# A change to a kernel

A Trainium2 kernel in raw Bass. Each change is traced through the code before it is run; then its result is given, and at the end why.

## The inputs

From the reference program:

~~~python
D_MODEL = 1024
BATCH = 1
SEQ = 128
DEPTH = 1
DEC_BATCH = 1
DEC_SEQ = 512
PAST_LEN = 128
GRID_W = 64
MLSTM_WIDTH = 1024
MLSTM_HEADS = 4
MLSTM_HEAD_DIM = MLSTM_WIDTH // MLSTM_HEADS
MLSTM_CHUNK = 64
S5_WIDTH = 512
S5_GROUP = 16
S5_GROUPS = S5_WIDTH // S5_GROUP
S5_STATE = 64
N_EXPERTS = 16
EXPERT_FF = 1536
CAPACITY_FACTOR = 2
N_DIRS = 2
N_MOD = 6
EPS = 1e-6
IN_SPLITS = [MLSTM_WIDTH, 2 * MLSTM_WIDTH, 3 * MLSTM_WIDTH, 4 * MLSTM_WIDTH,
             4 * MLSTM_WIDTH + 4 * MLSTM_HEADS,
             4 * MLSTM_WIDTH + 4 * MLSTM_HEADS + S5_WIDTH,
             4 * MLSTM_WIDTH + 4 * MLSTM_HEADS + S5_WIDTH + D_MODEL]
IN_COLS = 4 * MLSTM_WIDTH + 4 * MLSTM_HEADS + S5_WIDTH + 2 * D_MODEL
kernel_name = "hybrid_mlstm_s5_ec_diffusion_step"
~~~

The reference program's inputs, by name, type and shape:

~~~text
x_prompt: float32 [1, 128, 1024]
x_sample: float32 [1, 512, 1024]
state_mlstm_C: float32 [1, 1, 2, 4, 256, 256]
state_mlstm_n: float32 [1, 1, 2, 4, 256]
state_mlstm_m: float32 [1, 1, 2, 4]
state_s5_re: float32 [1, 1, 2, 32, 64]
state_s5_im: float32 [1, 1, 2, 32, 64]
c: float32 [1, 1024]
c_ctx: float32 [1024]
w_ada: float32 [1, 1024, 6144]
b_ada: float32 [1, 6144]
norm_mix: float32 [1, 1024]
norm_ffn: float32 [1, 1024]
w_in: float32 [1, 1024, 6672]
b_gate: float32 [1, 4, 4]
head_norm: float32 [1, 4, 256]
s5_a_re: float32 [1, 2, 32, 64]
s5_a_im: float32 [1, 2, 32, 64]
s5_log_dt: float32 [1, 2, 32]
s5_b_re: float32 [1, 32, 64, 16]
s5_b_im: float32 [1, 32, 64, 16]
s5_c_re: float32 [1, 2, 32, 16, 64]
s5_c_im: float32 [1, 2, 32, 16, 64]
s5_d: float32 [1, 512]
w_glu: float32 [1, 512, 512]
b_glu: float32 [1, 512]
w_pA: float32 [1, 1024, 1024]
w_pB: float32 [1, 512, 1024]
w_out: float32 [1, 1024, 1024]
w_router: float32 [1, 1024, 16]
b_router: float32 [1, 16]
w_e1: float32 [1, 16, 1024, 1536]
w_e3: float32 [1, 16, 1024, 1536]
w_e2: float32 [1, 16, 1536, 1024]
norm_final: float32 [1024]
~~~

## The kernel

This version passes the check below. Parts that the changes do not touch are left out, as marked.

~~~python
from contextlib import ExitStack
import numpy as np
import concourse.bass as bass
from concourse import mybir
F32 = mybir.dt.float32
F32R = mybir.dt.float32r
U32 = mybir.dt.uint32
I32 = mybir.dt.int32
ALU = mybir.AluOpType
ACT = mybir.ActivationFunctionType
AX = mybir.AxisListType
P = 128
D = 1024
# ... lines 14 to 19 stand in the diff
SW, GC, GN, SP_ = 512, 16, 32, 64
L = 8
JL, JC = LAT // L, CTX // L
J = JL + JC
NS_ = (JL + 1) + (JC + 1)
QG = 8
NQ = GN // QG
E, FF = 16, 1536
CAPL, CAPC = 2 * LAT // E, 2 * CTX // E
# ... lines 29 to 32 left out
EPS = 1e-6
# ... lines 34 to 43 left out
class Chain:
    def __init__(self, eng, sem):
        self.eng, self.sem, self.n = eng, sem, 0
    def __call__(self, ins):
        self.n += 1
        ins.then_inc(self.sem, 1)
        self.eng.wait_ge(self.sem, self.n)
def program(nc, ar, out):
    with ExitStack() as ctx:
        def sb(name, shape, dt=F32, stack=None):
            return (stack or ctx).enter_context(nc.sbuf_tensor(name, shape, dt))
        sems = {}
        def sem(name):
            if name not in sems:
                sems[name] = ctx.enter_context(nc.semaphore(name))
            return sems[name]
# ... lines 60 to 65 left out
        PS = [ctx.enter_context(nc.psum_tensor(f"bank{i}", [P, 512], F32)) for i in range(8)]
# ... lines 67 to 69 left out
        meanw = sb("meanw", [P, P])
        modT = sb("modT", [P, 48, 2])
        gain = sb("gain", [P, 2, KD, 2])
        xT = sb("xT", [P, KD, TOK])
        rsb = sb("rsb", [P, TOK])
        sq = sb("sq", [P, 2, TOK])
        gpar = sb("gpar", [H, 6])
        wr = sb("wr", [P, KD, E])
        hT = sb("hT", [P, KD, TOK])
        acts = ctx.enter_context(ExitStack())
        W = sb("W", [P, NSLOT, 4096], F32, acts)
        hbT = sb("hbT", [P, 4, TOK], F32, acts)
# ... lines 82 to 87 left out
        w_out = ar["w_out"][0].rearrange("(k p) n -> p k n", p=P)
# ... lines 89 to 96 left out
        CH_A = len(plan)
        for c in range(4, 12):
            ada_piece(c, 1)
        CH_H = len(plan)
        def piece(parts, freed_by, value):
            plan.append((parts, freed_by, value, (1 + len(plan) - CH_H) % NSLOT))
        for h in range(H):
            o = h * DH
            piece([(8, 0, w_in[:, :, C_Q + o:C_Q + o + DH]), (8, DH, w_in[:, :, C_K + o:C_K + o + DH])],
# ... lines 106 to 121 stand in the diff
            landed.append(per_slot[slot])
            before.append(last_in[slot])
            last_in[slot] = c
        issued = [0]
        def wslot(c, kt=8):
            return W[:, plan[c][3], 0:kt * 512].rearrange("p (k n) -> p k n", k=kt)
        def load_weights(eng, upto):
            while issued[0] < min(upto, len(plan)):
                c = issued[0]
                if before[c] is not None:
                    eng.wait_ge(sem(plan[before[c]][1]), plan[before[c]][2])
                for kt, at, src in plan[c][0]:
                    n = src.shape[2]
                    eng.dma_start(wslot(c, kt)[:, :, at:at + n], src).then_inc(sem(f"ring{plan[c][3]}"), 16)
                issued[0] += 1
        def have_weights(eng, c):
            eng.wait_ge(sem(f"ring{plan[c][3]}"), landed[c])
        def ada_at(c):
            return c if c < 4 else CH_A + c - 4
        def pe_ada(pe, c, bank):
            have_weights(pe, ada_at(c))
            for k in range(KD):
                mm = pe.matmul(PS[bank][0:2, :], cs[:, k, :], wslot(ada_at(c))[:, k, :], start=(k == 0), stop=(k == 7))
            mm.then_inc(sem("ada_done"), 1)
            pe.wait_ge(sem("ada_row"), c + 1)
            for n in range(4):
                mm = pe.transpose(PS[bank][:, 2 * n:2 * n + 2], adar[:, c % 2, n * P:(n + 1) * P], ident[0:2, 0:2])
            mm.then_inc(sem("ada_turned"), 1)
        def act_ada(act, c, bank):
            act.wait_ge(sem("ada_done"), c + 1)
            act.activation(adar[:, c % 2, :], PS[bank][0:2, :], ACT.Copy).then_inc(sem("ada_row"), 1)
        def dve_ada(dve, c, bank):
            dve.wait_ge(sem("ada_turned"), c + 1)
            dve.tensor_tensor(modT[:, 4 * c:4 * c + 4, :], PS[bank][:, 0:8].rearrange("p (n s) -> p n s", s=2),
                              bc(par[:, PC_BADA + 4 * c:PC_BADA + 4 * c + 4].unsqueeze(2), [P, 4, 2]),
                              ALU.add).then_inc(sem("mod_in"), 1)
        def dve_gain(dve, n, pc):
            return dve.scalar_tensor_tensor(gain[:, n], modT[:, 24 * n + 8:24 * n + 16, :], 1.0,
                                            bc(par[:, pc:pc + 8].unsqueeze(2), [P, KD, 2]), ALU.add, ALU.mult)
        def pe_mean_square(pe, n):
            for k in range(KD):
                pe.wait_ge(sem("squares"), 8 * n + k + 1)
                pe.matmul(PS[6][:, 0:LAT], meanw[:], sq[:, k % 2, 0:LAT], start=(k == 0), stop=(k == 7))
                pe.matmul(PS[7][:, 0:CTX], meanw[:], sq[:, k % 2, LAT:TOK], start=(k == 0),
                          stop=(k == 7)).then_inc(sem("squares_summed"), 1)
        def act_square(act, n, k):
            if k >= 2:
                act.wait_ge(sem("squares_summed"), 8 * n + k - 1)
            act.activation(sq[:, k % 2, :], xT[:, k, :], ACT.Square).then_inc(sem("squares"), 1)
        def dve_inverse_mean(dve, v, n, tmp):
            dve.wait_ge(sem("squares_summed"), 8 * n + 8)
            v(dve.tensor_scalar(tmp[:, 0:LAT], PS[6][:, 0:LAT], EPS, None, ALU.add))
            v(dve.tensor_scalar(tmp[:, LAT:TOK], PS[7][:, 0:CTX], EPS, None, ALU.add))
            dve.reciprocal(tmp[:], tmp[:]).then_inc(sem("inverse_mean"), 1)
        def act_rms(act, n, tmp):
            act.wait_ge(sem("inverse_mean"), n + 1)
            act.activation(rsb[:], tmp[:], ACT.Sqrt).then_inc(sem("rms"), 1)
        def dve_normalise(dve, n):
            dve.wait_ge(sem("rms"), n + 1)
            for k in range(KD):
                if k >= 2:
                    dve.wait_ge(sem("modulated"), 8 * n + k - 1)
                dve.tensor_tensor(sq[:, k % 2, :], xT[:, k, :], rsb[:], ALU.mult).then_inc(sem("normalised"), 1)
        def act_modulate(act, n, dst):
            for k in range(KD):
# ... lines 187 to 189 left out
                act.activation(dst[:, k, 0:LAT], sq[:, k % 2, 0:LAT], ACT.Identity,
                               scale=gain[:, n, k, 0:1], bias=modT[:, 24 * n + k, 0:1])
                act.activation(dst[:, k, LAT:TOK], sq[:, k % 2, LAT:TOK], ACT.Identity,
                               scale=gain[:, n, k, 1:2],
                               bias=modT[:, 24 * n + k, 1:2]).then_inc(sem("modulated"), 1)
# ... lines 195 to 204 left out
        CA = sb("CA", [P, 2, QG, L + 1, GC], F32, s5)
# ... lines 206 to 210 left out
        with ExitStack() as st:
# ... lines 212 to 214 left out
            tmp = sb("tmp", [P, TOK], F32, st)
# ... lines 216 to 220 left out
            def _(sp):
# ... lines 222 to 226 left out
                sp.dma_start(xT[:], ar["xT"]).then_inc(sem("x_in"), 16)
# ... lines 228 to 238 left out
            def _(pool):
                pool.memset(meanw[:], 1.0 / D).then_inc(sem("meanw_set"), 1)
# ... lines 241 to 244 left out
                wr = bc(t5[:, 7, :].unsqueeze(2), [P, GN, GC])
                wi = bc(t5[:, 8, :].unsqueeze(2), [P, GN, GC])
                pool.tensor_tensor(tb[:, 0], s5bc[:, 0], wr, ALU.mult)
                p(pool.tensor_tensor(tb[:, 1], s5bc[:, 1], wi, ALU.mult))
                p(pool.tensor_tensor(bb[:, 0], tb[:, 0], tb[:, 1], ALU.subtract))
                pool.tensor_tensor(tb[:, 0], s5bc[:, 0], wi, ALU.mult)
                p(pool.tensor_tensor(tb[:, 1], s5bc[:, 1], wr, ALU.mult))
                p(pool.tensor_tensor(bb[:, 1], tb[:, 0], tb[:, 1], ALU.add))
# ... lines 253 to 257 left out
            def _(act):
# ... lines 259 to 275 left out
                act_rms(act, 0, tmp)
                act_ada(act, 2, 0)
                act_ada(act, 3, 1)
                act_modulate(act, 0, hT)
# ... lines 280 to 285 left out
                pe.wait_ge(sem("meanw_set"), 1)
# ... lines 287 to 291 left out
            def _(dve):
# ... lines 293 to 299 left out
                v(dve.tensor_scalar(t5[:, 7, :], t5[:, 6, :], float(1 / (2 * np.pi)), MAGIC, ALU.mult, ALU.add))
                v(dve.tensor_scalar(t5[:, 7, :], t5[:, 7, :], MAGIC, None, ALU.subtract))
# ... lines 302 to 304 left out
                for cc in (c1, c2, c3):
                    v(dve.scalar_tensor_tensor(t5[:, 6, :], t5[:, 7, :], -cc, t5[:, 6, :], ALU.mult, ALU.add))
# ... lines 307 to 311 left out
                v(dve.tensor_scalar(ph[:, 0, :], t5[:, 7, :], -2.0, 1.0, ALU.mult, ALU.add))
# ... lines 313 to 317 left out
                def cmul(dr, di, ar_, ai_, br_, bi_, t):
# ... lines 319 to 322 left out
                    dve.tensor_tensor(dr, t[0], t[1], ALU.subtract)
# ... lines 324 to 333 left out
                F, B = slice(0, SP_), slice(SP_, P)
# ... lines 335 to 353 left out
                for k in range(KD):
                    dve.tensor_tensor(xT[:, k, 0:LAT], xT[:, k, 0:LAT], posT[:, k], ALU.add).then_inc(sem("x_pos"), 1)
# ... lines 356 to 364 left out
        def pool_coefficients(pool, q):
# ... lines 366 to 379 left out
            pool.tensor_tensor(ci, ta, tb_, ALU.add).then_inc(sem("cb_ready"), 1)
# ... lines 381 to 396 left out
        with ExitStack() as st:
            g16 = sb("g16", [16, TOK], F32, st)
            G = W[0:H, 2, 0:4 * TOK].rearrange("h (g t) -> h g t", g=4)
# ... lines 400 to 402 left out
            R = zC[:].rearrange("p a b -> p (a b)")[0:H, 0:6 * TOK].rearrange("h (x t) -> h x t", x=6)
# ... lines 404 to 409 left out
            def _(sp):
                sp.wait_ge(sem("gates_copied"), 2)
                for g in range(4):
                    sp.dma_start(G[:, g, :], g16[H * g:H * g + H, :]).then_inc(sem("gates_turned"), 16)
# ... lines 414 to 452 left out
            def _(act):
# ... lines 454 to 457 left out
                def out_u(m):
# ... lines 459 to 463 left out
                    act.activation(dst[:, JL:J, :], PS[4 + m % 2][:, 0:CTX].rearrange("p (j i) -> p j i", i=L),
                                   ACT.Copy).then_inc(sem("u_copied"), 1)
# ... lines 466 to 468 left out
                for d in range(2):
                    act.activation(R[:, 2 + d, 0:LAT], Mx[:, d, 0:LAT], ACT.Exp, scale=-1.0, bias=gpar[:, 4 + d:5 + d])
                    ins = act.activation(R[:, 4 + d, :], cum[:, d, :], ACT.Exp, scale=-1.0)
                ins.then_inc(sem("rows_ready"), 1)
# ... lines 473 to 509 left out
        with ExitStack() as st:
# ... lines 511 to 521 left out
            F, B = slice(0, SP_), slice(SP_, P)
# ... lines 523 to 542 left out
            def _(pe):
# ... lines 544 to 562 left out
                def lags(q):
# ... lines 564 to 568 left out
                    for g in range(QG):
                        n = 4 * q + g // 2
                        bank = 6 + n % 2
# ... lines 572 to 607 left out
            def _(act):
                def turned_coefficients(q):
                    for b in range(4):
                        act.wait_ge(sem("cb_turned"), 4 * q + b + 1)
                        act.activation(CT[:, b // 2, 4 * (b % 2):4 * (b % 2) + 4, :].rearrange("p g j -> p (g j)"),
                                       PS[2 + b][:], ACT.Copy).then_inc(sem("ct_copied"), 1)
                def additions(q):
                    if q:
                        act.wait_ge(sem("xp_copied"), q)
                    for r in range(2):
                        for b in range(2):
                            act.wait_ge(sem("s5_v_done"), 4 * q + 2 * r + b + 1)
                            src = PS[2 + 2 * r + b][:, 0:4 * J].rearrange("p (g j) -> p g j", g=4)
# ... lines 621 to 624 left out
                            act.activation(V[B, r, gg, JL + 2:NS_], src[B, :, JL:J][:, :, ::-1],
                                           ACT.Copy).then_inc(sem("v_copied"), 1)
                turned_coefficients(0)
                additions(0)
                for q in range(NQ):
                    for b in range(4):
# ... lines 631 to 633 left out
                        act.activation(Kt[:, 2 * b:2 * b + 2, :].rearrange("p g x -> p (g x)"),
                                       PS[6 + b % 2][0:GC, 0:2 * (2 * L - 1) * GC],
                                       ACT.Copy).then_inc(sem("lags_copied"), 1)
# ... lines 637 to 639 left out
                    for r in range(2):
                        dst = CAo[:, r].rearrange("p g (i c) -> p g i c", c=GC)
                        act.activation(dst[F], CA[F, r, :, 1:L + 1, :], ACT.Copy)
                        ins = act.activation(dst[B], CA[B, r, :, 0:L, :], ACT.Copy)
                    ins.then_inc(sem("cao_ready"), 1)
# ... lines 645 to 649 left out
                    for b in range(2):
                        act.wait_ge(sem("s5_y_done"), 2 * q + b + 1)
                        c0 = (QG * q + 4 * b) * GC
                        act.activation(zC[:, :, c0:c0 + 4 * GC].rearrange("p i (g c) -> p g i c", c=GC),
                                       PS[b][0:J, :].rearrange("p (g i c) -> p g i c", g=4, i=L),
                                       ACT.Copy).then_inc(sem("z_copied"), 1)
                    act_ada(act, 5 + 2 * q, 7)
            @block.vector
            def _(dve):
# ... lines 659 to 661 left out
                for q in range(NQ):
# ... lines 663 to 665 left out
                    for d, own in enumerate((F, B)):
                        for r in range(2):
                            ins = dve.tensor_copy(bbz[own, d, r], bb[own, r, g, :])
                    ins.then_inc(sem("bbz_ready"), 1)
# ... lines 670 to 697 left out
                    dve.tensor_tensor(k0, k0, kd[:], ALU.add).then_inc(sem("lags_ready"), 1)
# ... lines 699 to 718 left out
                    for r in range(2):
# ... lines 720 to 722 left out
                        ins = dve.tensor_copy(Xp[B, r, :, JL:J], V[B, r, :, JL + 1:NS_ - 1][:, :, ::-1])
                    ins.then_inc(sem("xp_copied"), 1)
                    dve_ada(dve, 4 + 2 * q, 7)
                dve_ada(dve, 11, 7)
        with ExitStack() as st:
            zT = sb("zT", [P, 4, TOK], F32, st)
            gz = sb("gz", [P, 4, TOK], F32, st)
            sg = sb("sg", [P, 2, TOK], F32, st)
# ... lines 731 to 769 left out
            def _(dve):
# ... lines 771 to 776 left out
                for m in range(4):
                    dve.wait_ge(sem("glu_sig"), m + 1)
                    dve.tensor_tensor(hbT[:, m, :], gz[:, m, :], sg[:, m % 2, :], ALU.mult).then_inc(sem("hb_ready"), 1)
        s5.close()
        haT = sb("haT", [P, KD, TOK], F32, acts)
        with ExitStack() as st:
# ... lines 783 to 934 left out
            def _(act):
                a = chain(act, "act")
                def out_qk(h):
                    for m in range(4):
                        u = 9 * h + m
                        act.wait_ge(sem("qk_done"), 5 * h + m + 1)
                        act.activation(qk[:, h % 2, m, 0:LAT], PS[u % 2][:, :], ACT.Copy,
                                       scale=DH ** -0.5 if m < 2 else 1.0).then_inc(sem("proj_copied"), 1)
                    act.wait_ge(sem("qk_done"), 5 * h + 5)
                    for x in range(2):
                        ins = act.activation(qk[:, h % 2, 2 * x:2 * x + 2, LAT:TOK],
                                             PS[2][:, 256 * x:256 * x + 256].rearrange("p (m t) -> p m t", m=2),
                                             ACT.Copy, scale=1.0 if x else DH ** -0.5)
                    ins.then_inc(sem("proj_copied"), 1)
                def out_vo(h):
                    for t in range(NT):
                        u = 9 * h + 4 + t
                        act.wait_ge(sem("vo_done"), NT * h + t + 1)
                        act.activation(vt[:, h % 2, t, 0:DH], PS[u % 2][:, 0:DH], ACT.Copy)
                        act.activation(og[:, h % 2, t, :], PS[u % 2][:, DH:2 * DH],
                                       ACT.Sigmoid).then_inc(sem("proj_copied"), 1)
                def decays(h):
                    act.wait_ge(sem("negmd_ready"), h + 1)
                    for s in range(NT):
                        for d in range(2):
                            col = colT[:, s, d, h:h + 1]
                            if s == 4:
                                act.activation(Pm[:, d, PW - CTX:PW], negMd[:, d, LAT:TOK], ACT.Exp, bias=col)
                                at = TOK - 1 if d == 0 else LAT
                                ins = act.activation(wk[:, d:d + 1], negMd[:, d, at:at + 1], ACT.Exp, bias=col)
# ... lines 965 to 967 left out
                            ins = act.activation(Pm[:, d, dg:dg + P], negMd[:, d, s * P:(s + 1) * P], ACT.Exp, bias=col)
                            if d == 0 and s < 3:
                                ins = act.activation(Pm[:, d, o + P:o + (4 - s) * P], PS[3][:, (s + 1) * P:LAT],
                                                     ACT.Exp, bias=col)
                            if d == 1 and s > 0:
                                ins = act.activation(Pm[:, d, o:o + s * P], PS[4][:, 0:s * P], ACT.Exp, bias=col)
                        ins.then_inc(sem("decay_ready"), 1)
                def inter(h):
                    for n in range(8):
# ... lines 977 to 980 left out
                        act.activation(Qs[:, d, :], PS[6 + d][:, 0:DH + 1], ACT.Copy,
                                       scale=colT[:, t, 2 + d, h:h + 1]).then_inc(sem("inter_ready"), 1)
                def finish(h):
                    act.wait_ge(sem("ms_inv"), h + 1)
                    act.activation(rs5[:], ssq[:], ACT.Sqrt).then_inc(sem("rs_ready"), 1)
                    for r, bank in enumerate((5, 3, 4)):
                        act.wait_ge(sem("h_turned"), 3 * h + r + 1)
                        w = 256 if r < 2 else P
                        for f in range(2):
                            ins = act.activation(haT[:, 2 * h + f, r * 256:r * 256 + w], PS[bank][:, f * w:(f + 1) * w],
                                                 ACT.Copy, scale=par[:, PC_HN + 2 * h + f:PC_HN + 2 * h + f + 1])
                        ins.then_inc(sem("ha_ready"), 1)
                    if h:
                        act.wait_ge(sem("c_out"), 32 * h)
                    for n in range(4):
                        act.wait_ge(sem("c_done"), 4 * h + n + 1)
                        act.activation(Co[:, n, :], PS[6 + n % 2][:, 0:DH + 1], ACT.Copy).then_inc(sem("co_ready"), 1)
# ... lines 998 to 1008 left out
            def _(dve):
                v = chain(dve, "dve")
                def weigh(h):
                    dve.wait_ge(sem("m_spread"), h + 1)
                    for d, mask in enumerate((mask_f, mask_b)):
                        dve.tensor_tensor(negMd[:, d, 0:LAT].rearrange("p (s t) -> p s t", s=4),
                                          PS[3 + d][:, :].rearrange("p (s t) -> p s t", s=4),
                                          bc(mask.unsqueeze(1), [P, 4, P]), ALU.add)
                        ins = dve.tensor_tensor(negMd[:, d, LAT:TOK], PS[5][:, d * P:(d + 1) * P], mask, ALU.add)
                    ins.then_inc(sem("negmd_ready"), 1)
                    for s in range(NT):
                        dve.wait_ge(sem("scores_done"), NT * h + s + 1)
                        dve.wait_ge(sem("decay_ready"), NT * h + s + 1)
                        for d in range(2):
                            if s == 4:
                                x, sc = Pm[:, d, PW - CTX:PW], PS[5][:, 2 * P:3 * P]
                            elif d == 0:
# ... lines 1026 to 1028 left out
                            ins = dve.tensor_tensor(x, x, sc, ALU.mult)
                        ins.then_inc(sem("p_ready"), 1)
                def combine(h):
                    for n in range(10):
                        t, d = n // 2, n % 2
                        dve.wait_ge(sem("pv_done"), 10 * h + n + 1)
                        if t < 4:
                            dve.wait_ge(sem("inter_ready"), 8 * h + n + 1)
                            dve.tensor_tensor(nd[:, d, :], PS[3 + d][:, 0:DH + 1], Qs[:, d, :],
                                              ALU.add).then_inc(sem("nd_ready"), 1)
# ... lines 1039 to 1048 left out
                        v(dve.scalar_tensor_tensor(x, nd[:, 1, 0:DH], rr[:, 1:2], x, ALU.mult, ALU.add))
# ... lines 1050 to 1052 left out
                def finish(h):
                    v(dve.tensor_scalar(ssq[:], ssq[:], 1.0 / DH, EPS, ALU.mult, ALU.add))
                    dve.reciprocal(ssq[:], ssq[:]).then_inc(sem("ms_inv"), 1)
                    dve.wait_ge(sem("rs_ready"), h + 1)
                    for t in range(NT):
                        ins = dve.tensor_scalar(hacc[:, t, :], hacc[:, t, :], rs5[:, t:t + 1], None, ALU.mult)
                    ins.then_inc(sem("hn_ready"), 1)
                    dve.wait_ge(sem("ha_ready"), 3 * h + 3)
                    for d in range(2):
                        ins = dve.tensor_scalar(kw[:, d, :], PS[4][:, 2 * P:4 * P], wk[:, d:d + 1], None, ALU.mult)
                    ins.then_inc(sem("kw_ready"), 1)
                dve.tensor_copy(selH[:], bc(ident[0:H, 0:H].unsqueeze(2), [H, H, P])).then_inc(sem("sel_ready"), 1)
                dve.memset(vt[:, :, :, DH:DH + 1], 1.0).then_inc(sem("ones_set"), 1)
                for h in range(H):
                    weigh(h)
                    combine(h)
# ... lines 1069 to 1077 stand in the diff
                with nc.allow_non_contiguous_dma(reason="small"):
                    sp.dma_start(wr[:], ar["w_router"][0].rearrange("(k p) e -> p k e", p=P)).then_inc(sem("wr_in"), 16)
# ... lines 1080 to 1112 stand in the diff
                    pe.wait_ge(sem("modulated"), 8 + k + 1)
                    pe.matmul(PS[0][0:E, :], wr[:, k, :], hT[:, k, 0:LAT], start=(k == 0), stop=(k == 7))
                    mm = pe.matmul(PS[1][0:E, 0:CTX], wr[:, k, :], hT[:, k, LAT:TOK], start=(k == 0), stop=(k == 7))
# ... lines 1116 to 1129 stand in the diff
                act_rms(act, 1, tmp)
                act_modulate(act, 1, hT)
# ... lines 1132 to 1154 stand in the diff
        acts.close()
        moe = ctx.enter_context(ExitStack())
        w1 = sb("w1", [P, NRAW, KD, FT * P], F32, moe)
        w3 = sb("w3", [P, NRAW, KD, FT * P], F32, moe)
        w2 = sb("w2", [P, NRAW, FT, D], F32, moe)
        gval = sb("gval", [CAP, E], F32, moe)
        gidx = sb("gidx", [CAP, E], I32, moe)
        we1 = ar["w_e1"][0].rearrange("e (k p) f -> p e k f", p=P)
        we3 = ar["w_e3"][0].rearrange("e (k p) f -> p e k f", p=P)
        we2 = ar["w_e2"][0].rearrange("e (t p) d -> p e t d", p=P)
        def load_up(sp, name, e, q):
            tile, src = (w1, we1) if name == "w1" else (w3, we3)
            c = q * FT * P
            sp.dma_start(tile[:, q % NRAW], src[:, bass.ds(e, 1), :, c:c + FT * P].rearrange("p e k f -> p (e k) f")
# ... lines 1169 to 1172 left out
        with ExitStack() as st:
            lgT = rsb[0:E, :]
# ... lines 1175 to 1200 left out
            def _(pe):
                pe.wait_ge(sem("lgT_ready"), 1)
                for t in range(NT):
                    mm = pe.transpose(PS[7][:, E * t:E * t + E], lgT[:, t * P:(t + 1) * P], ident[0:E, 0:E])
                mm.then_inc(sem("logits_turned"), 1)
                for t in range(NT):
                    if t >= 2:
                        pe.wait_ge(sem("htok_ready"), t - 1)
                    for k in range(KD):
                        mm = pe.transpose(PS[1 + 2 * (t % 2) + k // 4][:, (k % 4) * P:(k % 4 + 1) * P],
                                          hT[:, k, t * P:(t + 1) * P], ident)
# ... lines 1212 to 1220 left out
            def _(act):
                act.wait_ge(sem("lg_shifted"), 1)
                act.activation(lg[:], lg[:], ACT.Exp).then_inc(sem("lg_exp"), 1)
                for t in range(NT):
                    act.wait_ge(sem("h2_turned"), t + 1)
                    for x in range(2):
                        ins = act.activation(token_rows(t)[:, x * 512:(x + 1) * 512], PS[1 + 2 * (t % 2) + x][:, :],
                                             ACT.Copy)
                    ins.then_inc(sem("htok_ready"), 1)
            @block.vector
            def _(dve):
                v = chain(dve, "dve")
                dve.wait_ge(sem("logits_done"), 1)
                dve.tensor_copy(lgT[:, 0:LAT], PS[0][0:E, :])
                dve.tensor_copy(lgT[:, LAT:TOK], PS[1][0:E, 0:CTX]).then_inc(sem("lgT_ready"), 1)
                dve.wait_ge(sem("logits_turned"), 1)
                v(dve.tensor_tensor(lg[:], PS[7][:, 0:NT * E].rearrange("p (t e) -> p t e", t=NT),
                                    bc(par[:, PC_BR:PC_BR + E].unsqueeze(1), [P, NT, E]), ALU.add))
                v(dve.tensor_reduce(mx[:], lg[:], AX.X, ALU.max))
                dve.tensor_tensor(lg[:], lg[:], bc(mx[:].unsqueeze(2), [P, NT, E]),
                                  ALU.subtract).then_inc(sem("lg_shifted"), 1)
                dve.wait_ge(sem("lg_exp"), 1)
                v(dve.tensor_reduce(mx[:], lg[:], AX.X, ALU.add))
                v(dve.reciprocal(mx[:], mx[:]))
                dve.tensor_tensor(lg[:], lg[:], bc(mx[:].unsqueeze(2), [P, NT, E]),
                                  ALU.mult).then_inc(sem("aff_ready"), 1)
                dve.wait_ge(sem("aff_turned"), 1)
                dve.tensor_copy(af[:, 0:LAT], PS[5][0:E, :])
                v(dve.tensor_copy(af[:, LAT:TOK], PS[6][0:E, 0:CTX]))
                for lo, hi, at, cap in ((0, LAT, 0, CAPL), (LAT, TOK, CAPL, CAPC)):
                    for o in range(at, at + cap, 8):
                        v(dve.max(topv[:, o:o + 8], af[:, lo:hi]))
                        v(dve.max_index(topi[:, o:o + 8], topv[:, o:o + 8], af[:, lo:hi]))
                        if o + 8 < at + cap:
                            v(dve.match_replace(af[:, lo:hi], topv[:, o:o + 8], af[:, lo:hi], -1.0))
                v(dve.tensor_copy(topf[:], topi[:]))
                dve.tensor_scalar(topf[:, CAPL:CAP], topf[:, CAPL:CAP], float(LAT), None,
                                  ALU.add).then_inc(sem("top_ready"), 1)
# ... lines 1259 to 1261 left out
        with ExitStack() as st:
            rows = hT[:].rearrange("p k t -> p (k t)")
# ... lines 1264 to 1268 left out
            xeT = [x.rearrange("p (k c) -> p k c", k=KD) for x in (rsb[:], sq[:, 1, :])]
# ... lines 1270 to 1283 left out
            def experts(eng, begin, step, after=0):
                def half(i, o, h, coming=None):
                    for x, q in enumerate(range(h * FG // 2, (h + 1) * FG // 2)):
# ... lines 1287 to 1327 left out
            def _(pool):
# ... lines 1329 to 1334 left out
                def scatter(e):
# ... lines 1336 to 1340 left out
                    pool.indirect_dma_start(out=ar["moe"][:, :],
                                            out_offset=bass.IndirectOffsetOnAxis(ap=gidx[:, e:e + 1], axis=0),
                                            in_=ys[:, e % 2, :], in_offset=None, compute_op=ALU.add
# ... lines 1344 to 1353 left out
            def _(pe):
# ... lines 1355 to 1360 left out
                def down(i, o, q):
# ... lines 1362 to 1366 left out
                    for t in range(FT):
                        for x in range(2):
                            for j, (a, b) in enumerate(PARTS):
# ... lines 1370 to 1410 left out
            def _(act):
                def begin(i, u):
                    act.wait_ge(sem("x_turned"), 2 * i + (u + 1))
                    for x in range(2):
                        act.activation(xeT[u][:, 4 * x:4 * x + 4, :].rearrange("p k c -> p (k c)"),
                                       PS[4 + x][:, 0:4 * CAP], ACT.Copy)
                        ins = act.activation(x_h[:, u, 4 * x:4 * x + 4, :].rearrange("p k c -> p (k c)"),
                                             PS[4 + x][:, 0:4 * CAP], ACT.Copy)
                    ins.then_inc(sem("x_high"), 1)
                def finish(i, o, q):
# ... lines 1421 to 1428 left out
                    act.activation(w2_h[:, q % 2], w2[:, q % NRAW], ACT.Copy).then_inc(sem("w2_high"), 1)
                    act.wait_ge(sem("hid_turned"), n + 1)
                    act.activation(hid_h[:, q % 2, :], PS[6 + q % 2][:, 0:HC], ACT.Copy).then_inc(sem("hid_high"), 1)
                def step(i, o, q):
# ... lines 1433 to 1436 left out
                    act.activation(w1_h[:, q % 2], w1[:, q % NRAW], ACT.Copy).then_inc(sem("w1_high"), 1)
# ... lines 1438 to 1444 left out
            def _(dve):
                def begin(i, u):
                    dve.wait_ge(sem("x_high"), 2 * i + (u + 1))
                    dve.tensor_tensor(x_l[:, u], xeT[u], x_h[:, u].bitcast(F32), ALU.subtract).then_inc(sem("x_split"), 1)
# ... lines 1449 to 1456 left out
                def finish(i, o, q):
# ... lines 1458 to 1466 left out
                    dve.tensor_tensor(w2_l[:, q % 2], w2[:, q % NRAW], w2_h[:, q % 2].bitcast(F32),
                                      ALU.subtract).then_inc(sem("w2_split"), 1)
                    dve.wait_ge(sem("hid_high"), n + 1)
                    dve.tensor_tensor(hid_l[:, q % 2, :], PS[6 + q % 2][:, 0:HC], hid_h[:, q % 2, :].bitcast(F32),
                                      ALU.subtract).then_inc(sem("hid_split"), 1)
                def step(i, o, q):
# ... lines 1473 to 1476 left out
                    dve.tensor_tensor(w1_l[:, q % 2], w1[:, q % NRAW], w1_h[:, q % 2].bitcast(F32),
                                      ALU.subtract).then_inc(sem("w1_split"), 1)
# ... lines 1479 to 1488 left out
        with ExitStack() as st:
            mt = sb("mt", [P, NT, D], F32, st)
            yT = sb("yT", [P, KD, TOK], F32, st)
            tmp = sb("tmp9", [P, TOK], F32, st)
# ... lines 1493 to 1524 left out
            def _(dve):
                v = chain(dve, "dve")
                for k in range(KD):
# ... lines 1528 to 1530 left out
                    dve.scalar_tensor_tensor(xT[:, k, LAT:TOK], PS[2 + k % 2][:, 0:CTX], modT[:, 40 + k, 1:2],
                                             xT[:, k, LAT:TOK], ALU.mult, ALU.add).then_inc(sem("x3_ready"), 1)
                dve_inverse_mean(dve, v, 2, tmp)
                dve.wait_ge(sem("rms"), 3)
                for k in range(KD):
                    if k >= 2:
                        dve.wait_ge(sem("y_done"), k - 1)
                    dve.tensor_tensor(sq[:, k % 2, :], xT[:, k, :], rsb[:], ALU.mult).then_inc(sem("normalised"), 1)
# ... lines 1539 to 1547 left out
def kernel(**inputs):
# ... lines 1549 to 1552 left out
    both = lambda a: np.concatenate([a, a], 0)
# ... lines 1554 to 1579 left out
    ar = {k: nc.dram_tensor(k + "_dram", a.shape, mybir.dt.from_np(a.dtype), kind="ExternalInput").ap()
          for k, a in arrays.items()}
    ar["moe"] = nc.dram_tensor("moe_dram", (TOK, D), F32, kind="Internal").ap()
    ar["u"] = nc.dram_tensor("u_dram", (SW, TOK), F32, kind="Internal").ap()
    ar["h2"] = nc.dram_tensor("h2_dram", (TOK, D), F32, kind="Internal").ap()
# ... lines 1585 to 1594 left out
~~~

## The check

Each version is built for the chip and then run in the instruction-level simulator with its race detector on. The run must end, and the outputs must be finite and agree with the reference within bounds. A version can fail by a data race, a semaphore race, a deadlock, NaN or inf, wrong values, a read of memory that it has not written, or a refusal by the build. The simulator fills memory that was never written with NaN and refuses most reads of bytes that still belong to an earlier tile.

## Change 1, to the kernel above

~~~diff
--- before.py
+++ after.py
@@ -14,6 +14,7 @@
 KD = D // P
 LAT, CTX = 512, 128
 TOK = LAT + CTX
+TH = TOK // 2
 NT = TOK // P
 H, DH = 4, 256
 MW = H * DH
@@ -106,16 +107,22 @@
                   "qk_done", 5 * (h + 1))
             piece([(8, 0, w_in[:, :, C_V + o:C_V + o + DH]), (8, DH, w_in[:, :, C_O + o:C_O + o + DH])],
                   "vo_done", NT * (h + 1))
+        steps = []
+        for m in range(4):
+            steps += [("G", m, k) for k in range(8)] + [("A", m, k) for k in range(8)] + [("B", m, k) for k in range(4)]
+        for m in range(2):
+            steps += [("O", m, k) for k in range(8)]
+        ends = {kind + str(m): n + 1 for n, (kind, m, k) in enumerate(steps)}
         CH_M = len(plan)
         for m in range(4):
             o = 256 * m
             piece([(8, 0, w_in[:, :, C_GA + o:C_GA + o + 256]), (8, 256, w_in[:, :, C_GB + o:C_GB + o + 256])],
-                  "merge_done", 4 * (2 * m + 1) + 2)
+                  "parts_ready", ends[f"G{m}"])
             piece([(8, 0, w_pA[:, :, o:o + 256]), (4, 256, w_pB[:, :, o:o + 256])],
-                  "merge_done", 4 * (2 * m + 1) + 4)
+                  "parts_ready", ends[f"B{m}"])
         CH_O = len(plan)
         for m in range(2):
-            piece([(8, 0, w_out[:, :, 512 * m:512 * m + 512])], "out_done", 4 * (m + 1))
+            piece([(8, 0, w_out[:, :, 512 * m:512 * m + 512])], "parts_ready", ends[f"O{m}"])
         landed, before, per_slot, last_in = [], [], [0] * NSLOT, [None] * NSLOT
         for c, (parts, _, _, slot) in enumerate(plan):
             per_slot[slot] += 16 * len(parts)
@@ -1069,9 +1076,25 @@
                     finish(h)
         with ExitStack() as st:
             mg = sb("mg", [P, KD, TOK], F32, st)
-            sg = sb("sg2", [P, 2, TOK], F32, st)
-            tm = sb("tm", [P, 2, TOK], F32, st)
+            sg = sb("sg2", [P, 4, TOK], F32, st)
+            tm = sb("tm", [P, 2, TH], F32, st)
             tmp = sb("tmp6", [P, TOK], F32, st)
+            AHEAD, RING = 2, 3
+            a_h = sb("a_h", [P, RING, TOK], F32R, st)
+            a_l = sb("a_l", [P, RING, TOK], F32R, st)
+            w_h = sb("w_h", [P, RING, 512], F32R, st)
+            w_l = sb("w_l", [P, RING, 512], F32R, st)
+            def operands(n):
+                kind, m, k = steps[n]
+                act_of = {"G": hT, "A": haT, "B": hbT, "O": mg}[kind]
+                c = CH_O + m if kind == "O" else CH_M + 2 * m + (0 if kind == "G" else 1)
+                lo, hi = {"G": (0, 512), "A": (0, 256), "B": (256, 512), "O": (0, 512)}[kind]
+                return act_of[:, k, :], c, wslot(c)[:, k, lo:hi], (hi - lo), lo // P
+            def after_step(n, kinds, leave):
+                if n >= AHEAD:
+                    kind, m, k = steps[n - AHEAD]
+                    if kind in kinds and ends[kind + str(m)] == n - AHEAD + 1:
+                        leave(kind, m)
             block = st.enter_context(nc.Block())
             @block.sync
             def _(sp):
@@ -1080,33 +1103,24 @@
                 load_weights(sp, len(plan))
             @block.tensor
             def _(pe):
-                for m in range(KD):
-                    cg, cp = CH_M + 2 * (m // 2), CH_M + 2 * (m // 2) + 1
-                    for x in range(4):
-                        if m >= 1:
-                            pe.wait_ge(sem("gate_sig" if x < 2 else "branch_used"), 2 * (m - 1) + x % 2 + 1)
-                        c = cg if x < 2 else cp
-                        have_weights(pe, c)
-                        src = (hT, hT, haT, hbT)[x]
-                        kt = 4 if x == 3 else 8
-                        o = 256 * (x % 2) + (m % 2) * P
-                        for k in range(kt):
-                            w = wslot(c)[:, k, o:o + P]
-                            pe.matmul(PS[x][:, :], w, src[:, k, 0:LAT], start=(k == 0), stop=(k == kt - 1))
-                            mm = pe.matmul(PS[4 + x][:, 0:CTX], w, src[:, k, LAT:TOK],
-                                           start=(k == 0), stop=(k == kt - 1))
-                        mm.then_inc(sem("merge_done"), 1)
-                pe.wait_ge(sem("mg_ready"), KD)
-                for m in range(KD):
-                    c = CH_O + m // 4
-                    have_weights(pe, c)
-                    if m >= 2:
-                        pe.wait_ge(sem("x2_ready"), m - 1)
-                    for k in range(KD):
-                        w = wslot(c)[:, k, (m % 4) * P:(m % 4 + 1) * P]
-                        pe.matmul(PS[m % 2][:, :], w, mg[:, k, 0:LAT], start=(k == 0), stop=(k == 7))
-                        mm = pe.matmul(PS[2 + m % 2][:, 0:CTX], w, mg[:, k, LAT:TOK], start=(k == 0), stop=(k == 7))
-                    mm.then_inc(sem("out_done"), 1)
+                for n, (kind, m, k) in enumerate(steps):
+                    _, _, _, width, j0 = operands(n)
+                    pe.wait_ge(sem("parts_ready"), n + 1)
+                    for j in range(width // P):
+                        for x in range(2):
+                            bank = 2 * (j0 + j) + x
+                            if k == 0:
+                                if kind in "AB":
+                                    pe.wait_ge(sem("gate_sig"), 8 * m + bank + 1)
+                                elif kind == "O" and m:
+                                    pe.wait_ge(sem("x2_ready"), j + 1)
+                                elif m or kind == "O":
+                                    pe.wait_ge(sem("branch_used"), 8 * (m - 1 if kind == "G" else 3) + bank + 1)
+                            for i, (wp, ap) in enumerate(((w_h, a_h), (w_h, a_l), (w_l, a_h))):
+                                mm = pe.matmul(PS[bank][:, 0:TH], wp[:, n % RING, j * P:(j + 1) * P],
+                                               ap[:, n % RING, x * TH:(x + 1) * TH], start=(k == 0 and i == 0),
+                                               stop=(i == 2 and n + 1 == ends[kind + str(m)]))
+                    mm.then_inc(sem("step_done"), 1)
                 pe_mean_square(pe, 1)
                 pe.wait_ge(sem("wr_in"), 16)
                 for k in range(KD):
@@ -1116,14 +1130,23 @@
                 mm.then_inc(sem("logits_done"), 1)
             @block.scalar
             def _(act):
-                for m in range(KD):
-                    for x in range(2):
-                        act.wait_ge(sem("merge_done"), 4 * m + x + 1)
-                        if m:
-                            act.wait_ge(sem("branch_used"), 2 * (m - 1) + x + 1)
-                        act.activation(sg[:, x, 0:LAT], PS[x][:, :], ACT.Sigmoid)
-                        act.activation(sg[:, x, LAT:TOK], PS[4 + x][:, 0:CTX],
+                def sigmoids(kind, m):
+                    act.wait_ge(sem("step_done"), ends[kind + str(m)])
+                    if m:
+                        act.wait_ge(sem("branch_used"), 8 * m)
+                    for b in range(8):
+                        act.activation(sg[:, b // 2, (b % 2) * TH:(b % 2 + 1) * TH], PS[b][:, 0:TH],
                                        ACT.Sigmoid).then_inc(sem("gate_sig"), 1)
+                for n, (kind, m, k) in enumerate(steps):
+                    a_raw, c, w_raw, width, _ = operands(n)
+                    have_weights(act, c)
+                    if kind == "O":
+                        act.wait_ge(sem("mg_ready"), k // 2 + 1)
+                    if n >= RING:
+                        act.wait_ge(sem("step_done"), n - RING + 1)
+                    act.activation(a_h[:, n % RING, :], a_raw, ACT.Copy)
+                    act.activation(w_h[:, n % RING, 0:width], w_raw, ACT.Copy).then_inc(sem("high_ready"), 1)
+                    after_step(n, "G", sigmoids)
                 for k in range(KD):
                     act.wait_ge(sem("x2_ready"), k + 1)
                     act_square(act, 1, k)
@@ -1132,23 +1155,47 @@
             @block.vector
             def _(dve):
                 v = chain(dve, "dve")
-                for m in range(KD):
-                    if m:
-                        dve.wait_ge(sem("mg_ready"), m)
-                    for x in range(2):
-                        dve.wait_ge(sem("gate_sig"), 2 * m + x + 1)
-                        dve.wait_ge(sem("merge_done"), 4 * m + 2 + x + 1)
-                        dve.tensor_tensor(tm[:, x, 0:LAT], sg[:, x, 0:LAT], PS[2 + x][:, :], ALU.mult)
-                        dve.tensor_tensor(tm[:, x, LAT:TOK], sg[:, x, LAT:TOK], PS[6 + x][:, 0:CTX],
-                                          ALU.mult).then_inc(sem("branch_used"), 1)
-                    dve.wait_ge(sem("branch_used"), 2 * m + 2)
-                    dve.tensor_tensor(mg[:, m, :], tm[:, 0, :], tm[:, 1, :], ALU.add).then_inc(sem("mg_ready"), 1)
-                for m in range(KD):
-                    dve.wait_ge(sem("out_done"), m + 1)
-                    dve.scalar_tensor_tensor(xT[:, m, 0:LAT], PS[m % 2][:, :], modT[:, 16 + m, 0:1], xT[:, m, 0:LAT],
-                                             ALU.mult, ALU.add)
-                    dve.scalar_tensor_tensor(xT[:, m, LAT:TOK], PS[2 + m % 2][:, 0:CTX], modT[:, 16 + m, 1:2],
-                                             xT[:, m, LAT:TOK], ALU.mult, ALU.add).then_inc(sem("x2_ready"), 1)
+                def leave(kind, m):
+                    dve.wait_ge(sem("step_done"), ends[kind + str(m)])
+                    if kind == "A":
+                        dve.wait_ge(sem("gate_sig"), 8 * m + 4)
+                        for b in range(4):
+                            t = slice((b % 2) * TH, (b % 2 + 1) * TH)
+                            dve.tensor_tensor(mg[:, 2 * m + b // 2, t], sg[:, b // 2, t], PS[b][:, 0:TH],
+                                              ALU.mult).then_inc(sem("branch_used"), 1)
+                    elif kind == "B":
+                        dve.wait_ge(sem("gate_sig"), 8 * m + 8)
+                        for b in range(4):
+                            t = slice((b % 2) * TH, (b % 2 + 1) * TH)
+                            dve.wait_ge(sem("order_dve"), v.n)
+                            dve.tensor_tensor(tm[:, b % 2, :], sg[:, 2 + b // 2, t], PS[4 + b][:, 0:TH],
+                                              ALU.mult).then_inc(sem("branch_used"), 1)
+                            dve.wait_ge(sem("branch_used"), 8 * m + 4 + b + 1)
+                            x = mg[:, 2 * m + b // 2, t]
+                            ins = dve.tensor_tensor(x, x, tm[:, b % 2, :], ALU.add)
+                            if b == 3:
+                                ins.then_inc(sem("mg_ready"), 1)
+                                dve.wait_ge(sem("mg_ready"), m + 1)
+                            else:
+                                v(ins)
+                    else:
+                        for j in range(4):
+                            x = xT[:, 4 * m + j, :]
+                            g = modT[:, 16 + 4 * m + j, :]
+                            dve.scalar_tensor_tensor(x[:, 0:TH], PS[2 * j][:, 0:TH], g[:, 0:1], x[:, 0:TH],
+                                                     ALU.mult, ALU.add)
+                            dve.scalar_tensor_tensor(x[:, TH:LAT], PS[2 * j + 1][:, 0:LAT - TH], g[:, 0:1],
+                                                     x[:, TH:LAT], ALU.mult, ALU.add)
+                            dve.scalar_tensor_tensor(x[:, LAT:TOK], PS[2 * j + 1][:, LAT - TH:TH], g[:, 1:2],
+                                                     x[:, LAT:TOK], ALU.mult, ALU.add).then_inc(sem("x2_ready"), 1)
+                for n in range(len(steps)):
+                    a_raw, _, w_raw, width, _ = operands(n)
+                    dve.wait_ge(sem("high_ready"), n + 1)
+                    dve.tensor_tensor(a_l[:, n % RING, :], a_raw, a_h[:, n % RING, :].bitcast(F32), ALU.subtract)
+                    dve.tensor_tensor(w_l[:, n % RING, 0:width], w_raw, w_h[:, n % RING, 0:width].bitcast(F32),
+                                      ALU.subtract).then_inc(sem("parts_ready"), 1)
+                    after_step(n, "ABO", leave)
+                leave("O", 1)
                 dve_gain(dve, 1, PC_NFFN).then_inc(sem("gain_ready"), 1)
                 dve_inverse_mean(dve, v, 1, tmp)
                 dve_normalise(dve, 1)
~~~

### Trace

1. The diff, hunk by hunk.
 - `TH = TOK // 2` = 320.
 - The plan: `steps` and `ends` are added. Merge and output pieces are now freed by `parts_ready` instead of `merge_done`/`out_done`.
 - Tiles: `sg2` grows to 4 rows, `tm` becomes [P, 2, 320], and F32R rings `a_h`, `a_l`, `w_h`, `w_l` of depth 3 are added. Helpers `operands` and `after_step` are added.
 - PE: one loop over `steps`, three matmuls per bank half, banks 0 to 7; waits on `parts_ready`, `gate_sig`, `branch_used`, `x2_ready`; increments `step_done`.
 - ACT: rounded copies into `a_h`/`w_h`, increment of `high_ready`, and eight sigmoids per m.
 - DVE: remainders into `a_l`/`w_l`, increment of `parts_ready`, and `leave` for A, B and O. The tail (`pe_mean_square`, `act_square`) is unchanged.

2. Step numbers. Each m has 8 + 8 + 4 = 20 steps, four m make 80, and O adds 16, for 96. So `ends` has G0=8, A0=16, B0=20, G1=28, B3=80, O0=88, O1=96. Banks are `2 * (j0 + j) + x`: G uses 0..7, A uses 0..3, B (`lo // P` = 2) uses 4..7, and both O passes use 0..7. Each output is 320 fp32, within a 512-fp32 bank, and each bank holds one open group. `start` is set only on the first of the three products at k = 0, so no group clears another's bits.

3. Weight slots. Could a slot be reloaded while it is still being read? `parts_ready` n+1 is raised by DVE's read of `w_raw`, which follows `high_ready` n+1, which is raised by ACT's own read. Both readers are therefore done at `ends[...]`. ACT's `have_weights(act, c)` precedes its read, and DVE inherits that through `high_ready`. The B half is `wslot(c)[:, k, 256:512]` with k < 4; a kt=4 view has the same 512-wide rows, so the address agrees.

4. Operand rings. ACT at n = 3 rewrites slot 0 after `step_done` 1, i.e. after step 0. DVE's read of slot 0 preceded `parts_ready` 1, which PE awaited. DVE writes `a_l` only after `high_ready` n+1, behind that same ACT wait. At n = 95 the wait is `step_done` 93, step 92, slot 2: correct. The Trainium skill gives ACT and DVE strict FIFO queues and says that matmuls complete in program order, so the increment on the last matmul of a step covers the step.

5. F32R legality. ACT Copy and DVE subtract write the F32R tiles, and both matmul operands are F32R. SBUF to PSUM is PE's legal path. Every ring element read lies inside the `width` written in that step.

6. Gate evacuation. Does the delay deadlock? For m = 0, `sigmoids` runs at ACT n = 9, after its copies for steps 8 and 9; it waits `step_done` 8. PE step 8 waits `gate_sig` 1..4, and nothing in the sigmoids depends on step 8. For m = 1 it runs at n = 29 and waits `branch_used` 8, delivered by `leave("B", 0)` at DVE n = 21, which needs only `step_done` 20. PE step 20 waits `branch_used` 1..8; DVE reaches n = 21 with ACT needing only `step_done` 19. There is no cycle.

7. Merge arithmetic. A multiplies `sg[:, b // 2, t]` by bank b into `mg[:, 2m + b // 2, t]`; B uses `sg[:, 2 + b // 2]` and bank 4 + b. `branch_used` 8m + bank + 1 matches PE's wait. The `tm` row of b = 2 is reused after the chained add of b = 0. `dve.wait_ge(sem("order_dve"), v.n)` names a semaphore whose naming rule sits in left-out lines; that is not guessed at. `mg_ready` reaches m + 1 after chunk 2m + 1, matching ACT's `k // 2 + 1`.

8. Output pass 0. PE step 80 waits `branch_used` 25..32, delivered by `leave` at DVE n = 77 and n = 81; the latter needs ACT n = 81, i.e. `step_done` 79. That closes. `leave("O", 0)` runs at n = 89, after `step_done` 88. It reads banks 2j and 2j+1 and raises `x2_ready` to 1..4. Tokens split as 320 + 192 + 128, which is correct.

9. Output pass 1. PE step 88 waits `x2_ready` j + 1 before reusing banks 2j and 2j+1, so pass 0 is protected. n = 95 gives n - AHEAD = 93, so the loop never triggers O1, and `leave("O", 1)` after the loop runs once, waiting `step_done` 96. It reads banks 0 to 7 in order: j = 3 reads PS[6] and PS[7] last, raising `x2_ready` to 8.

10. Who writes PS[6] and PS[7] next? Right after step 95, PE enters `pe_mean_square(pe, 1)`, whose first lines are `pe.wait_ge(sem("squares"), 8 * n + k + 1)`, i.e. 9, then a matmul with `start=True` into `PS[6][:, 0:LAT]` and one into `PS[7][:, 0:CTX]`. Does `squares` 9 imply that DVE has read those banks? ACT, after its n = 95 copies, runs `act.wait_ge(sem("x2_ready"), k + 1)` with k = 0, i.e. 1. That value was reached in `leave("O", 0)` at j = 0. `act_square(act, 1, 0)` has no `squares_summed` wait for k < 2. So `squares` 9 needs nothing from `leave("O", 1)`.

11. Continuing: k = 1, 2, 3 need `x2_ready` 2, 3, 4, all from pass 0, and k = 2, 3 also `squares_summed` from PE itself. PE may therefore run four rounds of overwriting PS[6] and PS[7] with no wait on DVE. Only k = 4 needs `x2_ready` 5, from pass 1's j = 0, and k = 7 needs 8. The read `PS[2 * j][:, 0:TH]` at j = 3 is behind nine earlier DVE instructions that begin only at `step_done` 96, the moment PE becomes free to go on.

12. Does another wait order it? PE's waits before that write are `parts_ready` 96, `x2_ready` up to 4 and `squares` 9; each is met before `leave("O", 1)` starts. DVE's wait on `step_done` 96 orders only its start. In the old code pass O used only banks 0..3, so banks 6 and 7 were free; the new eight-bank layout removes that. The Trainium skill says that PE writing and VectorE reading one bank and quadrant at once is an error that the hardware does not arbitrate.

13. Rest of the tail: logits into PS[0] and PS[1] wait on `modulated` 9, far behind `x2_ready` 8 through the mean, so they are clean. SBUF grows by 63488 - 33280 = 30208 bytes per partition here; `NSLOT` and several tiles are in left-out lines, so the total cannot be formed.

14. Weighing: the unordered write of PS[6]/PS[7] against the last output reads exists on every schedule. Values would also be wrong if the overwrite wins, but the race detector is expected to report the access first. Space and the `order_dve` name are residual doubts only. Forecast: a data race on PSUM banks 6 and 7.

Verdict before the run: it fails with a data race (chance of passing: 4 in 100).

### Result

The version failed with a data race.

~~~text
PsumBankConflict: PSUM bank conflict (core 0): DVE READ(bank6) and the earlier PE WRITE(bank6) both use PSUM bank 6, partitions 0-31, and nothing orders them: the earlier instruction is PE instruction #3103 and engine DVE is only synchronized with PE instructions through #3100.
Prior Instruction I-5967 :  PE Matmult wait:S[squares]>=10 out=[dt.float32@bank6_set:[[512, 128], [1, 512]]] in=[dt.float32@sq_set+640:[[1280, 128], [1, 512]], dt.float32@meanw_set:[[128, 128], [1, 128]]] start_tensor_calc=False stop_tensor_calc=False tile_size=(128, 128) tile_position=(0, 0) 
Current Instruction I-6924 : DVE TensorScalarPtr out=[dt.float32@xT_set+4480:[[5120, 128], [1, 320]]] in=[dt.float32@bank6_set:[[512, 128], [1, 320]], dt.float32@modT_set+46:[[96, 128], [1, 1]], dt.float32@xT_set+4480:[[5120, 128], [1, 320]]] op0=AluOpType.mult reverse0=False op1=AluOpType.add reverse1=False apply_transpose=False is_tensor_scalar_addr=False is_scalar_tensor_tensor=True is_tensor_tensor_scan=False negate_second_output=False 
~~~

## Trying a fix

Steps 10 to 12 found it: the bank6 write waiting on `squares` 10 is PE #3103; the reader at xT+4480 is `leave("O", 1)`, j = 3, while DVE is synchronized only through #3100. PE must await `x2_ready` 8 before `pe_mean_square(pe, 1)`, which covers banks 6 and 7.

~~~diff
--- before.py
+++ after.py
@@ -1122,4 +1122,5 @@
                                                stop=(i == 2 and n + 1 == ends[kind + str(m)]))
                     mm.then_inc(sem("step_done"), 1)
+                pe.wait_ge(sem("x2_ready"), KD)
                 pe_mean_square(pe, 1)
                 pe.wait_ge(sem("wr_in"), 16)
~~~

`x2_ready` reaches 8 = `KD` only at the last output read, so both banks are free before PE overwrites them. No cycle arises: `leave("O", 1)` needs only `step_done` 96, which PE raises earlier. The patch adds no tile, and the reported read already lies past every `order_dve` wait. What remains is the numerical comparison, including expert choices after the three-product split, and any fault in the tail not yet simulated; both look small. Chance of passing: 90 in 100.

The patched version passed the check.

The run confirms the order and the build in the simulator; the patched version was not run on a chip. The patch cures the fault. Every mean-square round writes banks 6 and 7, so the overlap of these rounds with pass 1's reads, which it takes away, was the race itself; the same wait before `act_square(act, 1, 0)` would also serve. The forecast's "past every `order_dve` wait" holds for the waits printed under that name, in `leave("B", m)`; the `v(...)` waits of `dve_inverse_mean` come later.

## Why change 1 failed

The deciding rule, from the Trainium skill's PSUM page: accesses by two engines to one bank and quadrant must be ordered. The hardware does not stall but raises an error, and an early overwrite also loses output sums.

Before the change the output pass used banks 0 to 3, and PE's wait for `mg_ready` covered the merge's reads of 6 and 7.

On a chip, a run could end with that error and wrong data (not run).

The trace in hindsight. The forecast was right, and steps 10 and 11 decided it.

Step 6 is false in "which needs only `step_done` 20": `leave("B", 0)` also waits `gate_sig` 8, which ACT posts after its n = 9 copies, so the lack of a cycle stands. Step 12 is false in "each is met before `leave("O", 1)` starts": `squares` 9 can be met by then, but nothing orders it before that start.

Step 7 left the name `order_dve` to left-out lines and step 13 left the space total open. The patched version changes neither those lines nor any tile, and it built and ran to the end, which settles both doubts for this build and simulator only.

To carry over. When a rewritten matmul pass spreads over more PSUM banks, check the next phase's first writes to each newly used bank, and make sure that those writes wait, directly or through another engine's wait, for the last pass's reads of that bank.
